# A change to a kernel

A Trainium2 kernel in raw Bass. Each change is traced through the code before it is run; then its result is given, and at the end why.

## The inputs

From the reference program:

~~~python
D_MODEL = 1024
BATCH = 1
SEQ = 256
DEPTH = 1
PLE_DIM = 256
D_FF = 2816
FFN_RES_WEIGHT = 0.5
NORM_EPS = 1e-6
Q_BLOCK = 128
MLA_HEADS = 8
MLA_NOPE = 64
MLA_ROPE = 32
MLA_QK = MLA_NOPE + MLA_ROPE
MLA_V = 64
Q_LORA = 384
KV_LORA = 256
ROPE_BASE = 10000.0
SB_HEADS = 8
SB_HEAD_DIM = 64
SB_WIDTH = SB_HEADS * SB_HEAD_DIM
MLA_WIDTH = MLA_HEADS * MLA_V
COL_CQ = Q_LORA
COL_CKV = KV_LORA
COL_KROPE = MLA_ROPE
COL_SB = 3 * SB_WIDTH
COL_GATES = 2 * D_MODEL
IN_COLS = COL_CQ + COL_CKV + COL_KROPE + COL_SB + COL_GATES
SPLITS = list(np.cumsum([COL_CQ, COL_CKV, COL_KROPE, COL_SB])[:])
DEPTH_2 = 2
N_A_LAYERS = DEPTH_2 // 2
N_B_LAYERS = DEPTH_2 - N_A_LAYERS
N_HEADS = 16
HEAD_DIM = 64
N_KV_GROUPS = 4
HEADS_PER_GROUP = N_HEADS // N_KV_GROUPS
D_FF_2 = 4 * D_MODEL
CONV_WIDTH = 3
CMP_BLOCK = 32
CMP_STRIDE = 16
SEL_BLOCK = 64
SEL_TOP_N = 16
WINDOW = 512
PHI_HIDDEN = 256
N_BUCKETS = 32
MAX_DISTANCE = 128
EPS = 1e-6
NEG_INF = -1e30
FORCED_SCORE = 1e9
def setup_inputs(seed=0):
    out = dict(first_inputs(seed))
    for name, value in second_inputs(seed + 1).items():
        if name != "x":
            out[name + "_2"] = value
    return out
def setup_inputs(seed=0):
    import zlib
    import numpy as np
    out = dict(_drawn_inputs(seed))
    spreads = {}
    factors = {'ffn1_norm': 5.319,
     'mix_norm': 4.787,
     'q_latent_norm': 8.0,
     'kv_latent_norm': 8.0,
     'q_head_norm': 8.0,
     'k_head_norm': 8.0,
     'ffn2_norm': 16.116,
     'ple_norm': 200.0,
     'kv_norm_2': 10.466,
     'cmp_pe_k_2': 200.0,
     'cmp_pe_v_2': 155.781,
     'rel_bias_2': 9.742,
     'norm_mix_2': 3.404,
     'norm_mlp_2': 8.0,
     'p': 5.334,
     'w_ple_gate': 7.445,
     'w_ple_proj': 5.198}
    for name, (base, spread) in spreads.items():
        noise = np.random.default_rng([zlib.crc32(name.encode()), seed]).standard_normal(out[name].shape)
        drawn = base * np.exp(spread * noise) if base else spread * noise
        out[name] = __import__('jax').numpy.asarray(drawn.astype(out[name].dtype))
    for name, factor in factors.items():
        out[name] = (out[name] * factor).astype(out[name].dtype)
    return out
~~~

## The kernel

This version passes the check below. Parts that the changes do not touch are left out, as marked.

~~~python
from contextlib import ExitStack
import numpy as np
import concourse.bass as bass
from concourse import mybir
F32 = mybir.dt.float32
F32R = mybir.dt.float32r
BF16 = mybir.dt.bfloat16
I32 = mybir.dt.int32
ALU = mybir.AluOpType
ACT = mybir.ActivationFunctionType
AX = mybir.AxisListType
P = 128
S = 256
D = 1024
KT = D // P
FF = 2816 // P
MF = 4096 // P // 2
EPS = 1e-6
NEG = -1e30
RING = 3
CH = 2048
HEADS, NOPE, ROPE = 8, 64, 32
QK = NOPE + ROPE
NCMP = S // 16 - 1
NVALID0 = 7
G_HEADS = 16
PAIRS = G_HEADS // 2
LINE = 384
SKEW = LINE + 1
UPDATES = 4
# ... lines 31 to 39 left out
N_CHUNKS = _at
assert N_CHUNKS % RING == 0
NSA_Q = [C[f"nsa_q{j}"] for j in range(4)]
PHI = [C["phi_k"], C["phi_k"] + 1, C["phi_v"], C["phi_v"] + 1]
NSA_Q_BANK = (3, 6, 7, 5)
PHI_BANK = (1, 4)
PLE_GATE = [C["ple_gate0"]] + [C["ple_gate"] + j for j in range(3)]
# ... lines 47 to 60 left out
N_SMALL = _at
# ... lines 62 to 68 left out
N_CONST = _at
ACC, TURN, SUMS = 0, 4, 7
HID = {"ffn1": 0, "ffn2": FF, "mlp0": 2 * FF, "mlp1": 2 * FF + MF}
UPS = {"ffn1": FF, "ffn2": FF, "mlp0": MF, "mlp1": MF}
TILES = {"ffn1": FF, "ffn2": FF, "mlp0": 2 * MF, "mlp1": 2 * MF}
# ... lines 74 to 77 left out
ENDS = {"ffn1": 0, "ffn2": KT - 1}
SLOTS = (2, 0, 1)
DOWN_BANKS = (6, 0, 1, 2, 3, 0, 1, 2)
UPD = {"ffn1": 0, "mix": 8, "ffn2": 12, "ple": 20, "mix0": 24, "mlp0": 28, "kv": 36, "mlp1": 40, "final": 48}
NORMS = ["ffn1", "mix", "c_q", "c_kv", "head", "ffn2", "ple", "mix0", "mlp0", "kv", "mlp1", "final"]
NO = {n: i for i, n in enumerate(NORMS)}
# ... lines 84 to 88 left out
DRAIN = {"latent": 0, "sb": 3, "gates": 7, "conv": 15}
def down_of(stage, i):
    return C[stage] + UPS[stage] + i // 16, i // TILES[stage], i % TILES[stage] == TILES[stage] - 1
class Steps:
    def __init__(self, eng, sem):
        self.eng, self.sem, self.n = eng, sem, 0
    def inc(self, ins):
        ins.then_inc(self.sem, 1)
        self.n = self.n + 1
    def wait(self):
        self.eng.wait_ge(self.sem, self.n)
    def done(self, ins):
        self.inc(ins)
        self.wait()
def program(nc, x_t, p_t, positions, weights, small, consts, rel_bias, bias_rows, bias_skew, out):
    with ExitStack() as ctx:
        def sb(name, shape, dt=F32):
            return ctx.enter_context(nc.sbuf_tensor(name, shape, dt))
        def sem(name):
            return ctx.enter_context(nc.semaphore(name))
        bank = ctx.enter_context(nc.psum_tensor("bank", [P, 8, 512], F32))
# ... lines 110 to 119 left out
        heads = sb("heads", [P, 16, S])
# ... lines 121 to 137 left out
        mv = sb("mv", [P, 2, 512])
# ... lines 139 to 152 left out
        setup = sem("setup")
# ... lines 154 to 164 left out
        r_head, bc_ready, normed, k_raw, kr_ready, kr_done = (
            sem("r_head"), sem("bc_ready"), sem("normed"), sem("k_raw"), sem("kr_ready"), sem("kr_done"))
        m_scores, m_max, m_exp, m_prob, m_pt, m_ptc, m_pv = (
            sem("m_scores"), sem("m_max"), sem("m_exp"), sem("m_prob"), sem("m_pt"), sem("m_ptc"), sem("m_pv"))
        s_z, s_abs, s_min, s_ln, s_l, s_e, s_x, s_a, s_pv = (
            sem("s_z"), sem("s_abs"), sem("s_min"), sem("s_ln"), sem("s_l"), sem("s_e"), sem("s_x"), sem("s_a"),
            sem("s_pv"))
        merged_done = sem("merged_done")
# ... lines 173 to 190 left out
        def col(name, i=0, n=1):
            return par[:, SM[name] + i:SM[name] + i + n]
        def cst(name, n, i=0):
            return con[:, CN[name] + i:CN[name] + i + n]
        ident = cst("ident", P)
        flat = lambda t: t[:, :, :].rearrange("p a b -> p (a b)")
        x_flat, sq_flat, y_flat = flat(x_f), flat(sq), flat(y_f)
        x_hlf = x_hl[:, :, :, :].rearrange("p a b c -> p (a b c)")
        x_hf, x_lf = x_hlf[:, 0:KT * S], x_hlf[:, KT * S:2 * KT * S]
        by_l = lambda ap: ap.rearrange("p (l n) -> p l n", l=16)
        phi_second, phi_sum = second[0:60, 0, :, :], second[0:60, 1, :, :]
        two = lambda ap: ap.rearrange("p (a b) -> p a b", a=2)
        r_two = r_sb[:, :].rearrange("p (a b) -> p a b", a=1).to_broadcast([P, 2, S])
        m_p = [x_flat[:, 384 * i:384 * i + 384] for i in range(2)]
        m_t = [x_flat[:, 768 + 384 * i:1152 + 384 * i] for i in range(2)]
        s_t1 = x_flat[:, 1536:1920]
        s_t2, s_m, s_lm = (sq_flat[:, 384 * i:384 * i + 384] for i in range(3))
        s_p = [sq_flat[:, 1152 + 384 * i:1536 + 384 * i] for i in range(2)]
        v_cmp = mv[:, 0, 0:64]
        c_stat = mv[:, 1, 160:288].rearrange("p (a q h) -> p a q h", a=4, q=2)
        k_cmp = mv[:, 1, 0:64].rearrange("p (j e n) -> p j e n", j=2, e=2)
        nsa_g = mv[:, 1, 64:160].rearrange("p (a b) -> p a b", a=2)
        cmp_hid = sv[:, 0, 0:240].rearrange("p (w k n) -> p w k n", w=2, k=2)
        phi_h = sv[0:60, 1, :].rearrange("p (w n) -> p w n", w=2)
        second_flat = second[:, :, :, :].rearrange("p a b c -> p (a b c)")
        n_far = [x_flat[:, 0:1024], x_flat[:, 1024:2048], second_flat]
        n_own = [flat(t_ab), flat(hid_f), flat(nsa_p)]
        n_stat = [stat[:, 32 * i:32 * i + 32].rearrange("p (m q e b) -> p m q e b", m=4, q=2, e=2)
                  for i in range(3)]
        c_p = y_flat[:, 0:1024].rearrange("p (q t g n) -> p q t g n", q=2, t=4, g=4)
        c_t = y_flat[:, 1024:2048]
        c_n = (NVALID0, NCMP)
        k_rs, kr_cos, kr_sin = t_ab[:, 0, :], hid_f[64:128, 0, :], hid_f[64:128, 1, :]
        q_mult, lat_sq = second[:, 0, 0, :], second[:, 0, 1, :]
        rope_keys, rope_query = rope_tab[:, 0, :], rope_tab[:, 1, :]
        z_bank = (1, 3)
        sb_q, sb_k = y_f[:, 0:4, :], y_f[:, 4:8, :]
        gate = gate_or_bias
        lat_raw = heads[:, 0:5, :]
        n_q, n_ks, n_kw, n_vs, n_vw = heads[:, 0:8, :], heads[:, 8:10, :], heads[:, 10:12, :], heads[:, 12:14, :], heads[:, 14:16, :]
        def gate_parts(s):
            both = w_hi[:, s, 0:KT * P].rearrange("p (k b n) -> p k b n", k=KT, b=2)
            return both[:, :, 0, :], both[:, :, 1, :], raw[:, s, 0:KT * 64].rearrange("p (k n) -> p k n", k=KT)
        def n_parts(k):
            t, e = k // 2, k % 2
            far, own = n_far[t % 3][:, 512 * e:512 * e + 512], n_own[t % 3][:, 256 * e:256 * e + 256]
            return far[:, 0:256], far[:, 256:512], own[:, 0:128], own[:, 128:256]
        def n_scaled(eng, t, q):
            ap, n = (n_own[t % 3], 128) if q == 0 else (n_far[t % 3], 256)
            ap = ap.rearrange("p (e b n) -> p e b n", e=2, b=2)
            fac = n_stat[t % 3][:, 3, q, :, :].rearrange("p e (b n) -> p e b n", n=1).to_broadcast([P, 2, 2, n])
            return eng.tensor_tensor(ap, ap, fac, ALU.mult)
# ... lines 243 to 248 left out
        def _(sp):
# ... lines 250 to 263 left out
            sp.wait_ge(stored, 16 * UPDATES)
        @block.gpsimd
        def _(pool):
            for n, (t, value) in enumerate(((ones[:, :], 1.0), (zeros[:, :], 0.0), (v_pad[:, :, :], 0.0),
                                            (relb[32:33, :], NEG), (rope_query[0:64, :], 1.0))):
                if n >= 1:
                    pool.wait_ge(setup, n)
                nc.gpsimd.memset(t, value).then_inc(setup, 1)
            pool.wait_ge(setup, 5)
            def low(stage):
                b = HID[stage]
                for j in range(UPS[stage]):
                    pool.wait_ge(hid_hi, b + j + 1)
                    if stage in ("ffn1", "ffn2"):
                        at, src = slice(j, j + 1), hid_f[:, 0:1, :]
                    else:
                        at, src = slice(2 * j, 2 * j + 2), hid_f[:, :, :]
                    nc.gpsimd.tensor_tensor(hidden[:, at, 1, :], src, hidden[:, at, 0, :].bitcast(F32),
                                            ALU.subtract).then_inc(hid_lo, 1)
            low("ffn1")
            pool.wait_ge(bias_ready, 1)
            pool.dma_start(bias_rows.ap(), bias_1d[:, :]).then_inc(bias_out, 16)
            pool.wait_ge(bias_out, 16)
            pool.dma_start(bass.AP(tensor=bias_skew, offset=0, ap=[[P * SKEW, G_HEADS], [SKEW, P], [1, LINE]]),
                           bass.AP(tensor=bias_rows, offset=0, ap=[[LINE, G_HEADS], [0, P], [1, LINE]])
                           ).then_inc(bias_out, 16)
            pool.wait_ge(bias_out, 32)
            pool.wait_ge(m_pv, 2 * HEADS)
            pool.dma_start(heads[:, 0:2, :], p_t).then_inc(p_in, 16)
            pool.wait_ge(p_in, 16)
            low("ffn2")
            low("mlp0")
            pool.wait_ge(chunk_used, C["mlp0"] + 2 * MF)
            toeplitz = bass.AP(tensor=bias_skew, offset=P - 1, ap=[[LINE, P], [P * SKEW, G_HEADS], [1, S]])
            pool.dma_start(gate_or_bias[:, :, :], toeplitz).then_inc(bias_in, 16)
            pool.wait_ge(bias_in, 16)
            pool.wait_ge(op_lo, PC["mix1"] + 1)
            nc.gpsimd.memset(blk_k[:, :, :, 60:64].bitcast(F32), 0.0).then_inc(setup, 1)
            nc.gpsimd.memset(blk_v[:, :, :, 60:64].bitcast(F32), 0.0).then_inc(setup, 1)
            pool.wait_ge(op_lo, PC["blk_v"] + 1)
            nc.gpsimd.memset(y_flat[:, 0:1024], 0.0).then_inc(setup, 1)
            for t in range(PAIRS - 1):
                pool.wait_ge(n_fac, t + 1)
                n_scaled(nc.gpsimd, t, 0).then_inc(n_own_done, 1)
                n_scaled(nc.gpsimd, t, 1).then_inc(n_far_done, 1)
            low("mlp1")
        @block.scalar
        def _(act):
            st = Steps(act, act_step)
            def split(c, s, turn):
                act.wait_ge(raw_landed[s], 16 * turn)
                dst, src = w_hi[:, s, :], raw[:, s, :]
                if c is not None and c == C["nsa_gate"]:
                    dst, src = gate_parts(s)[0], gate_parts(s)[2]
                nc.scalar.activation(dst, src, ACT.Copy).then_inc(hi_split, 1)
            def nxt(c):
                if c + RING < N_CHUNKS:
                    act.wait_ge(chunk_used, c + 1)
                    split(c + RING, c % RING, (c + RING) // RING + 1)
            def nxt_in(c0, j, i, step):
                c = c0 + j
                act.wait_ge(chunk_used, i * step + (c + 1))
                split(None, c % RING, i * (step // RING) + (c // RING + 2))
            def hi(dst, src, full_sem=None, full_value=None, free=None):
                if full_sem is not None:
                    act.wait_ge(full_sem, full_value)
                if free is not None:
                    act.wait_ge(chunk_used, free)
                nc.scalar.activation(dst, src, ACT.Copy).then_inc(op_hi, 1)
            def gained_hi(dst, src, name, a, b):
                for t in range(a, b):
                    ins = nc.scalar.activation(dst[:, t - a, :], src[:, t - a, :], ACT.Copy, scale=col(name, t))
                ins.then_inc(op_hi, 1)
            def rsqrt(name, rows=slice(0, P), load=True):
                if load:
                    nc.scalar.preload_act_table_set("natural_log_exp_and_others")
                act.wait_ge(ms_ready, NO[name] + 1)
                st.done(nc.scalar.activation(t_a[rows, :], t_m[rows, :], ACT.Ln))
                nc.scalar.activation(t_exp[rows, :], t_a[rows, :], ACT.Exp, scale=-0.5).then_inc(r0_ready, 1)
# ... lines 343 to 356 left out
            def square(j):
                nc.scalar.activation(sq[:, 2 * j:2 * j + 2, :], h[:, 2 * j:2 * j + 2, :],
                                     ACT.Square).then_inc(sq_ready, 1)
            def norm(name, dst, free=None, chunks=(), last_chunk=None):
                operand(name, dst, free, chunks)
                if last_chunk is not None:
                    nxt(last_chunk)
                rsqrt(name)
            def second_half(stage, n, dst, src):
                nc.scalar.activation(dst, src, ACT.Copy).then_inc(second_out, 1)
# ... lines 367 to 457 left out
            def m_front(hd):
                act.wait_ge(m_max, hd + 1)
                for q in range(2):
                    c = slice(0, 128) if q == 0 else slice(128, 384)
                    o = 4 * (hd % 2) + q
                    nc.scalar.activation(m_p[hd % 2][:, c], m_p[hd % 2][:, c], ACT.Exp, scale=q_scale[:, q, hd:hd + 1],
                                         bias=stat[:, 8 + o:9 + o], accum_out=stat[:, 16 + o:17 + o]).then_inc(m_exp, 1)
            for hd in range(HEADS + 1):
                if hd < HEADS:
                    act.wait_ge(s_z, hd + 1)
                    if hd >= 1:
                        act.wait_ge(s_l, hd)
                    nc.scalar.activation(s_t1, bank[:, z_bank[hd % 2], 0:384], ACT.Abs).then_inc(s_abs, 1)
                    act.wait_ge(s_abs, hd + 1)
                    st.done(nc.scalar.activation(s_t1, s_t1, ACT.Exp, scale=-1.0))
                    nc.scalar.activation(s_t2, s_t1, ACT.Ln, bias=1.0).then_inc(s_ln, 1)
                    m_front(hd)
                if hd >= 1:
                    act.wait_ge(s_x, hd)
                    nc.scalar.activation(s_p[(hd - 1) % 2], s_p[(hd - 1) % 2], ACT.Exp).then_inc(s_a, 1)
                    act.wait_ge(m_pt, hd)
# ... lines 479 to 516 left out
            def conv_turn(i):
                nxt_in(c0, 0, i, 3)
                nxt_in(c0, 1, i, 3)
                act.wait_ge(conv_full, i + 1)
                nc.scalar.activation(y_h[:, bass.ds(i * 2, 2), :], y_f[:, bass.ds(i * 2, 2), :], ACT.Copy).then_inc(op_hi, 1)
                nxt_in(c0, 2, i, 3)
# ... lines 523 to 546 left out
            def phi_gate(w):
                act.wait_ge(chunk_used, PHI[2 * w + 1] + 1)
                nc.scalar.activation(phi_second[:, w, :], bank[64:124, PHI_BANK[w], 0:256], ACT.Copy).then_inc(phi_low, 1)
                act.wait_ge(phi_full, w + 1)
                if w == 1:
                    act.wait_ge(phi_hid, 1)
                nc.scalar.activation(t_exp[0:60, :], phi_sum[:, w, :], ACT.Sigmoid).then_inc(phi_sig, 1)
# ... lines 554 to 560 left out
            def n_exps(k):
                act.wait_ge(n_max, k + 1)
                ns = n_stat[k // 2 % 3]
                for m, ap in enumerate(n_parts(k)):
                    q, e, b = 1 - m // 2, k % 2, m % 2
                    nc.scalar.activation(ap, ap, ACT.Exp, scale=-1.0, bias=ns[:, 1, q, e, b:b + 1],
                                         accum_out=ns[:, 2, q, e, b:b + 1]).then_inc(n_exp, 1)
            def n_copies(t):
                act.wait_ge(n_pt, 2 * t + 1)
                if t >= 2:
                    act.wait_ge(n_pv, t - 1)
                nc.scalar.activation(nsa_t[:, t % 2, 0, 0:512], bank[:, 5, :], ACT.Copy).then_inc(n_ptc, 1)
                if t % 2 == 0:
                    act.wait_ge(n_pt, 2 * t + 2)
                    nc.scalar.activation(nsa_t[:, t % 2, :, 512:768], two(bank[:, 7, :]), ACT.Copy).then_inc(n_ptx, 1)
            def v_in(w):
                act.wait_ge(chunk_used, C["v_att"] + w + 1)
                for t in range(2):
                    nc.scalar.activation((n_vs, n_vw)[w][:, t, :], bank[:, 6 + w, t * 256:t * 256 + 256], ACT.Copy,
                                         scale=r_tok[:, 0, t:t + 1]).then_inc(v_done, 1)
# ... lines 581 to 593 left out
            for t in range(2, PAIRS + 2):
# ... lines 595 to 599 left out
                if t == 2:
                    act.wait_ge(c_pt, 1)
                    nc.scalar.activation(c_t[:, 512:1024], bank[:, 1, :], ACT.Copy).then_inc(c_ptc, 1)
                if t in (5, 7, 9):
                    m = (t - 5) // 2
# ... lines 605 to 611 left out
        def _(dve):
            st = Steps(dve, dve_step)
            V = nc.vector
            def split(s, count):
                dve.wait_ge(hi_split, count)
                V.tensor_tensor(w_lo[:, s, :], raw[:, s, :], w_hi[:, s, :].bitcast(F32), ALU.subtract).then_inc(lo_split, 1)
            def nxt(c):
                if c + RING == C["nsa_gate"]:
                    g_hi, g_lo, g_raw_ = gate_parts(c % RING)
                    dve.wait_ge(hi_split, c + RING + 1)
                    V.tensor_tensor(g_lo, g_raw_, g_hi.bitcast(F32), ALU.subtract).then_inc(lo_split, 1)
                elif c + RING < N_CHUNKS:
                    split(c % RING, c + RING + 1)
            def nxt_in(c0, j, i, step):
                split((c0 + j) % RING, i * step + (c0 + j + RING + 1))
            made = [0]
            def lo(dst, src, hi_part):
                made[0] += 1
                dve.wait_ge(op_hi, made[0])
                V.tensor_tensor(dst, src, hi_part.bitcast(F32), ALU.subtract).then_inc(op_lo, 1)
            def rsqrt(name, ss, width=D, r_out=None, last=None):
                dve.wait_ge(ss_ready, NO[name] + 1)
                V.tensor_scalar(t_m[:, :], ss, 1.0 / width, EPS, ALU.mult, ALU.add).then_inc(ms_ready, 1)
                newton(name, r_out, last)
            def newton(name, r_out, last=None):
                dve.wait_ge(r0_ready, NO[name] + 1)
                st.done(V.tensor_tensor(t_a[:, :], t_exp[:, :], t_exp[:, :], ALU.mult))
                st.done(V.scalar_tensor_tensor(out=t_a[:, :], in0=t_a[:, :], scalar=-0.5, in1=t_m[:, :],
                                               op0=ALU.mult, op1=ALU.mult))
                ins = V.scalar_tensor_tensor(out=r_out, in0=t_a[:, :], scalar=1.5, in1=t_exp[:, :],
                                             op0=ALU.add, op1=ALU.mult)
                if last is None:
                    st.done(ins)
                else:
                    ins.then_inc(last, 1)
            def gained_lo(dst, src, hi_part, name, a, b):
                made[0] += 1
                dve.wait_ge(op_hi, made[0])
                for t in range(a, b):
                    ins = V.scalar_tensor_tensor(out=dst[:, t - a, :], in0=src[:, t - a, :], scalar=col(name, t),
                                                 in1=hi_part[:, t - a, :].bitcast(F32), op0=ALU.mult,
                                                 op1=ALU.subtract)
                ins.then_inc(op_lo, 1)
            def operand_piece(name, d_h, d_l, j):
                assert made[0] == PC[name] + j
                a = slice(2 * j, 2 * j + 2)
                gained_lo(d_l[:, a, :], h[:, a, :], d_h[:, a, :], name, 2 * j, 2 * j + 2)
            def sum_step(name, j):
                dve.wait_ge(sq_ready, SQ[name] + j + 1)
                st.done(V.tensor_tensor(sq[:, 0:2, :], sq[:, 0:2, :], sq[:, 2 * j:2 * j + 2, :], ALU.add))
                if j == 3:
                    V.tensor_tensor(sq[:, 0, :], sq[:, 0, :], sq[:, 1, :], ALU.add).then_inc(sum_ready, 1)
            def sum_tiles(name):
                for j in range(1, 4):
                    sum_step(name, j)
            def update_piece(scale, j):
                hj = h[:, 2 * j:2 * j + 2, :]
                V.scalar_tensor_tensor(out=hj, in0=two(bank[:, ACC + j, :]), scalar=scale, in1=hj, op0=ALU.mult,
                                       op1=ALU.add).then_inc(h_upd, 1)
            def project_out(stage, following, d_h, d_l):
                c = C[stage]
                for j in range(4):
                    dve.wait_ge(chunk_used, c + j + 1)
                    update_piece(1.0, j)
                    if j >= 1:
                        operand_piece(following, d_h, d_l, j - 1)
                    if j < 3:
                        nxt(c + j)
                operand_piece(following, d_h, d_l, 3)
                sum_tiles(following)
                nxt(c + 3)
            def factor(name, bk=SUMS):
                rsqrt(name, bank[:, bk, 0:S], r_out=r_sb[:, :])
# ... lines 685 to 753 left out
            def rope_tables():
                dve.wait_ge(rope_sin, 1)
                st.done(V.tensor_scalar(rope_keys, rope_keys, cst("sign", 1), None, ALU.mult))
                dve.wait_ge(setup, 5)
                V.tensor_copy(rope_query[64:96, :], rope_keys[64:96, :])
                st.done(V.tensor_copy(rope_query[96:128, :], rope_keys[0:32, :]))
                V.scalar_tensor_tensor(out=q_mult, in0=rope_query, scalar=col("q_head"), in1=r_lat[:, 0, :],
                                       op0=ALU.mult, op1=ALU.mult)
            def latent_squares():
                for i, rows in enumerate((slice(0, 64), slice(64, 128))):
                    ins = V.scalar_tensor_tensor(out=lat_sq[rows, :], in0=r_lat[rows, i, :], scalar=1.0 / QK,
                                                 in1=r_lat[rows, i, :], op0=ALU.mult, op1=ALU.mult)
                st.done(ins)
            def rotary_key():
                V.scalar_tensor_tensor(out=kr_cos, in0=k_rs[64:128, :], scalar=col("k_rot")[64:128],
                                       in1=rope_keys[64:128, :], op0=ALU.mult, op1=ALU.mult)
                st.done(V.scalar_tensor_tensor(out=kr_sin, in0=k_rs[0:64, :], scalar=col("k_rot")[0:64],
                                               in1=rope_keys[0:64, :], op0=ALU.mult, op1=ALU.mult))
                V.tensor_tensor(kr_cos, kr_cos, kr_sin, ALU.add).then_inc(kr_ready, 1)
# ... lines 773 to 845 left out
            def keys_in(t):
                b = two(bank[:, 4 + t, :])
                dve.wait_ge(sq_ready, SQ["head"] + t + 6)
                for e in range(2):
                    k = heads[0:NOPE, 8 + 4 * t + e:8 + 4 * t + e + 3:2, :]
                    rows = slice(64 * e, 64 * e + 64)
                    lat = r_lat[rows, 1:2, :].to_broadcast([64, 2, S])
                    V.scalar_tensor_tensor(out=k, in0=b[rows], scalar=col("k_head")[rows], in1=lat, op0=ALU.mult,
                                           op1=ALU.mult).then_inc(qk_raw, 1)
            def normed_keys(p):
                dve.wait_ge(bc_ready, p // 2 + 1)
                y = heads[:, 8 + 2 * p:10 + 2 * p, :]
                V.tensor_tensor(y, y, two(bank[:, key_bank[p], :]), ALU.mult).then_inc(normed, 1)
# ... lines 859 to 870 left out
            for t in range(2):
                V.tensor_scalar(mv[:, t, :], bank[:, 2 + t, :], r_tok[:, 1, t:t + 1], None, ALU.mult).then_inc(qk_raw, 1)
            for p in range(2, 4):
                normed_keys(p)
            def gate_raw(j):
                dve.wait_ge(chunk_used, C["gates"] + j + 1)
                V.tensor_tensor(gate[:, 2 * j:2 * j + 2, :], two(bank[:, 6 + j % 2, :]), r_two,
                                ALU.mult).then_inc(drained, 1)
            def gates_in(j):
                gate_raw(j)
                nxt(C["gates"] + j)
            dve.wait_ge(rq_done, 2)
            for hd in range(HEADS + 1):
                o = 4 * (hd % 2)
                if hd < HEADS:
                    dve.wait_ge(s_z, hd + 1)
                    dve.wait_ge(s_abs, hd + 1)
                    V.tensor_scalar(s_m, bank[:, z_bank[hd % 2], 0:384], -1.0, 0.0, ALU.mult, ALU.min).then_inc(s_min, 1)
                    dve.wait_ge(m_scores, hd + 1)
                    mp = m_p[hd % 2]
                    if hd >= 2:
# ... lines 892 to 898 left out
                    V.tensor_tensor(stat[:, 8 + o:10 + o], stat[:, o:o + 2], q_minus[:, :, hd],
                                    ALU.mult).then_inc(m_max, 1)
                if hd >= 1:
                    dve.wait_ge(s_e, hd)
                    if hd >= 3:
                        dve.wait_ge(s_pv, hd - 2)
                    V.tensor_tensor(s_p[(hd - 1) % 2], bank[:, z_bank[(hd - 1) % 2], 0:384], cst("sb_neg", 384), ALU.add).then_inc(s_x, 1)
                if hd < HEADS:
                    dve.wait_ge(s_ln, hd + 1)
# ... lines 908 to 1022 left out
            def raw_in(w):
                dve.wait_ge(chunk_used, C["kv_raw"] + w + 1)
                V.tensor_tensor(kv_f[w][:, :, :], two(bank[:, TURN + w, :]), r_two, ALU.mult).then_inc(kv_done, 1)
            def blocks(w, halves):
                dve.wait_ge(kv_done, w + 1)
                pe = col("pe_k" if w == 0 else "pe_v", 0, 16)
                for half in halves:
                    for e in range(2):
                        rows = slice(64 * half, 64 * half + 64)
                        src = kv_f[w][64 * e:64 * e + 64, :, :].rearrange("p a (n l) -> p l a n", l=16)
                        dst = y_flat[rows, 960 * w:960 * w + 960].rearrange("p (l g n) -> p l g n", l=16, g=4)
                        V.tensor_tensor(dst[:, :, e:4:2, :], src[:, :, :, half:half + NCMP],
                                        pe[rows, :].rearrange("p (l a n) -> p l a n", a=1, n=1).to_broadcast(
                                            [64, 16, 2, NCMP]), ALU.add).then_inc(blk_ready, 1)
            def keys_in(w):
                dve.wait_ge(chunk_used, C["k_att"] + w + 1)
                V.tensor_tensor((n_ks, n_kw)[w], two(bank[:, (6, 0)[w], :]), r_two, ALU.mult).then_inc(kv_done, 1)
# ... lines 1040 to 1055 left out
            def query(j):
                dve.wait_ge(chunk_used, NSA_Q[j] + 1)
                V.scalar_tensor_tensor(out=n_q[:, 2 * j:2 * j + 2, :], in0=two(bank[:, NSA_Q_BANK[j], :]),
                                       scalar=0.125, in1=r_two, op0=ALU.mult, op1=ALU.mult).then_inc(q_done, 1)
# ... lines 1060 to 1074 left out
            def phi_silu(w):
                dve.wait_ge(phi_low, w + 1)
                V.tensor_tensor(phi_sum[:, w, :], bank[0:60, PHI_BANK[w], 0:256], phi_second[:, w, :],
                                ALU.add).then_inc(phi_full, 1)
                dve.wait_ge(phi_full, w + 1)
                dve.wait_ge(phi_sig, w + 1)
                V.tensor_tensor(phi_h[:, w, :], phi_sum[:, w, :], t_exp[0:60, :], ALU.mult).then_inc(phi_hid, 1)
# ... lines 1082 to 1102 left out
            def n_factors(t):
                ns, at = n_stat[t % 3], 3 * NSA_ORDER[2 * t] + 1
                g = nsa_g[:, :, :].rearrange("p q (e x) -> p q e x", e=4)[:, :, 2 * (t // 4):2 * (t // 4) + 2,
                                                                        at % 12:at % 12 + 2]
                dve.wait_ge(n_exp, 8 * t + 8)
                V.reciprocal(ns[:, 3], ns[:, 2]).then_inc(n_rec, 1)
                dve.wait_ge(n_rec, t + 1)
                V.tensor_tensor(ns[:, 3], ns[:, 3], g, ALU.mult).then_inc(n_fac, 1)
            def n_copies(t):
                dve.wait_ge(n_pt, 2 * t + 2)
                if t >= 2:
                    dve.wait_ge(n_pv, t - 1)
                V.tensor_copy(nsa_t[:, t % 2, 1, 0:512], bank[:, 6, :]).then_inc(n_ptd, 1)
                if t % 2 == 1:
                    V.tensor_copy(nsa_t[:, t % 2, :, 512:768], two(bank[:, 7, :])).then_inc(n_ptx, 1)
            dve.wait_ge(phi_t, 1)
            V.tensor_copy(sv[:, 0, 0:240], bank[:, 0, 0:240]).then_inc(phi_hid, 1)
            query(3)
            n_tops(0)
            n_tops(1)
            dve.wait_ge(phi_mm, 1)
            for e in range(2):
                rows = slice(64 * e, 64 * e + 64)
                src = bank[rows, 0, 256:288].rearrange("p (a b) -> p a b", a=2)
                ins = V.tensor_copy(k_cmp[rows, :, e, 0:NCMP], src[:, :, 0:NCMP])
            ins.then_inc(cmp_done, 1)
            for g in range(4):
                rows = slice(32 * g, 32 * g + NCMP)
                ins = V.tensor_copy(v_cmp[rows, :], bank[rows, 0, 320:384])
            ins.then_inc(cmp_done, 1)
            nxt(NSA_Q[3])
            n_factors(0)
            c_max, c_sum, c_rec, c_fac = (c_stat[:, m, :, :] for m in range(4))
            by_head = lambda ap: ap.rearrange("p (t g) -> p t g", t=4)
            dve.wait_ge(c_scores, 1)
            dve.wait_ge(setup, 8)
            for q in range(2):
                c = c_p[:, q, :, :, 0:c_n[q]]
                first = (159, 31)[q]
                bs = gate_or_bias[:, :, first:256:16].rearrange("p (g t) n -> p t g n", g=4)
                src = bank[:, q, :].rearrange("p (t g n) -> p t g n", t=4, g=4)[:, :, :, 0:c_n[q]]
                st.done(V.tensor_tensor(c, src, bs, ALU.add))
                st.done(V.tensor_reduce(by_head(c_max[:, q, :]), c, AX.X, ALU.max))
                mx = c_max[:, q, :].rearrange("p (t g n) -> p t g n", t=4, n=1).to_broadcast([P, 4, 4, c_n[q]])
                V.tensor_tensor(c, c, mx, ALU.subtract).then_inc(c_sub, 1)
            n_tops(2)
            n_tops(3)
            dve.wait_ge(c_exp, 2)
            for q in range(2):
                c = c_p[:, q, :, :, 0:c_n[q]]
                st.done(V.tensor_reduce(by_head(c_sum[:, q, :]), c, AX.X, ALU.add))
            st.done(V.reciprocal(c_rec, c_sum))
            for q in range(2):
                g0 = nsa_g[:, q, 0:48:3].rearrange("p (g t) -> p t g", g=4)
# ... lines 1157 to 1161 left out
            for t in range(2, PAIRS + 2):
# ... lines 1163 to 1173 left out
                if t == 2:
                    dve.wait_ge(c_pt, 1)
                    V.tensor_copy(c_t[:, 0:512], bank[:, 0, :]).then_inc(c_ptc, 1)
                if t == PAIRS + 1:
                    nxt(C["v_att"] + 1)
# ... lines 1179 to 1194 left out
        def _(pe):
            mm = nc.tensor.matmul
            def product(out_, s, c, m, x, start, stop, **kw):
                mm(out_, w_hi[:, s, c:c + m], x[:, 0, :], start=start, stop=False, **kw)
                mm(out_, w_hi[:, s, c:c + m], x[:, 1, :], start=False, stop=False, **kw)
                return mm(out_, w_lo[:, s, c:c + m], x[:, 0, :], start=False, stop=stop, **kw)
            def wide(out_, s, c, m, x, start, stop):
                kw = dict(skip_group_check=True)
                mm(out_, w_hi[:, s, c:c + m], x, start=start, stop=False, **kw)
                return mm(out_[:, 0:S], w_lo[:, s, c:c + m], x[:, 0, :], start=False, stop=stop, **kw)
            def arrived(count):
                pe.wait_ge(lo_split, count)
# ... lines 1207 to 1221 left out
            def two_pairs(c, banks, x, pieces, cut, between=None):
                n = NP[pieces]
                for a, b in ((0, cut), (cut, n)):
                    for j in range(2):
# ... lines 1226 to 1235 left out
                        if b == n:
                            last.then_inc(chunk_used, 1)
                            if j == 0 and between is not None:
                                between()
            def up(s, slot, x, pieces=None, first=False):
                if pieces is None:
                    for t in range(2):
# ... lines 1243 to 1272 left out
            def sum_squares(count, bk=SUMS, tile=0):
                pe.wait_ge(sum_ready, count)
                mm(bank[:, bk, 0:S], ones[:, :], sq[:, tile, :], start=True, stop=True).then_inc(ss_ready, 1)
            def transposed_factors(c, *srcs):
                pe.wait_ge(r_ready, c)
                for n, src in enumerate(srcs):
                    for t in range(2):
                        ins = nc.tensor.transpose(bank[:, SUMS, 256 * n + P * t:256 * n + P * t + P],
                                                  src[:, P * t:P * t + P], ident)
                ins.then_inc(rt_mm, 1)
# ... lines 1283 to 1308 left out
            def project(name, banks, x, piece, waits=None):
                for j, bk in enumerate(banks):
                    c = C[name] + j
                    arrived(c + 1)
                    if waits is not None and waits[j] is not None:
                        pe.wait_ge(drained, waits[j])
                    pair(c % RING, bk, x, piece if j == 0 else None).then_inc(chunk_used, 1)
            pe.wait_ge(setup, 4)
            feed_forward("ffn1", x_hl, 1)
            project("latent", [TURN], x_hl, "mix")
# ... lines 1319 to 1321 left out
            mm(bank[0:16, 6, 0:384], relb[:, :], con[0:33, CN["bucket"]:CN["bucket"] + 384], start=True,
               stop=True).then_inc(bias_mm, 1)
            for j in range(1, 3):
                c = C["latent"] + j
# ... lines 1326 to 1353 left out
            last.then_inc(k_raw, 1)
            kw = dict(skip_group_check=True)
            for hd in range(8):
                if hd % 2 == 0:
                    pe.wait_ge(sq_ready, SQ["head"] + hd // 2 + 2)
                rows = slice(32 * (hd % 2), 32 * (hd % 2) + 32)
                mm(bank[rows, SUMS, 0:S], cst("pick", 32, 31 - hd // 2), sq[:, hd, :], start=hd < 2, stop=hd >= 6, **kw)
            pe.wait_ge(sq_ready, SQ["head"] + 7)
            for o in range(4):
                rows = slice(64 + 32 * (o % 2), 96 + 32 * (o % 2))
                mm(bank[rows, SUMS, 0:S], cst("pick_two", 32, 31 - 2 * (o // 2)), x_f[:, o, :], start=o < 2, stop=o >= 2, **kw)
            mm(bank[:, SUMS, S:2 * S], con[64:96, CN["of_keys"]:CN["of_keys"] + P], x_f[64:96, 4, :], start=True,
               stop=True, **kw).then_inc(ss_ready, 1)
            pe.wait_ge(qk_raw, 2)
            tokens(s, lambda t: bank[:, 2 + t, :], 512, (3, 4), y_hl, [512, D + 512], True,
                   True).then_inc(chunk_used, 1)
            def gate_steps(a, b):
                for n in range(a, b):
# ... lines 1372 to 1383 left out
            def key_factors(first):
                for e in range(2):
                    for p in (first, first + 1):
                        at = 64 + 32 * (p % 2)
                        one = CN["ident"] + at + 2 * (p // 2) + e
                        row = con[at:at + 32, one:one + 1].to_broadcast([32, P])
                        ins = mm(bank[:, key_bank[p], e * S:e * S + S], row, t_b[at:at + 32, :], start=True, stop=True, **kw)
                ins.then_inc(bc_ready, 1)
            gate_steps(0, 8)
            pe.wait_ge(r_head, 1)
            for t in range(2):
                ins = nc.tensor.transpose(bank[:, 0, P * t:P * t + P], t_b[:, P * t:P * t + P], ident)
            ins.then_inc(rq_mm, 1)
            pe.wait_ge(qk_raw, 8)
            key_factors(0)
            gate_steps(8, 16)
            pe.wait_ge(rq_done, 2)
            pe.wait_ge(normed, 1)
            for hd in range(HEADS + 1):
                if hd < HEADS:
                    if hd >= 1:
                        pe.wait_ge(m_max, hd)
                    if hd == 1:
                        pe.wait_ge(normed, 4)
                    q, k = heads[:, hd, :], heads[:, 8 + hd, :]
                    mm(bank[:, 0, 0:128], q[:, 0:128], k[:, 0:128], start=True, stop=True)
                    mm(bank[:, 0, 128:384], q[:, 128:256], k, start=True, stop=True).then_inc(m_scores, 1)
                    if hd >= 2:
                        pe.wait_ge(s_x, hd - 1)
                    z = bank[:, z_bank[hd % 2], :]
                    r = slice(64 * (hd % 2), 64 * (hd % 2) + 64)
                    q, k = sb_q[r, hd // 2, :], sb_k[r, hd // 2, :]
                    mm(z[:, 0:256], k[:, 0:128], q, start=True, stop=False, **kw)
                    mm(z[:, 256:384], k[:, 128:256], q[:, 128:256], start=False, stop=False, **kw).then_inc(s_z, 1)
                if hd == 0:
                    pe.wait_ge(qk_raw, 10)
                    key_factors(2)
                    gate_steps(16, 32)
                if hd >= 1:
                    g = hd - 1
                    r = slice(64 * (g % 2), 64 * (g % 2) + 64)
                    pe.wait_ge(s_l, g + 1)
                    e = bank[:, z_bank[g % 2], :]
                    mm(e[:, 0:384], cst("tri", P), s_lm, start=False, stop=False, **kw)
                    mm(e[:, 128:256], ones[:, :], s_lm[:, 256:384], start=False, stop=True, **kw).then_inc(s_e, 1)
                    pe.wait_ge(m_prob, g + 1)
                    if g >= 1:
                        pe.wait_ge(m_ptc, g)
                    mp, b2 = m_p[g % 2], bank[:, 2, :]
                    for blk in range(3):
                        ins = nc.tensor.transpose(b2[:, blk * P:blk * P + P], mp[:, blk * P:blk * P + P], ident)
                    ins.then_inc(m_pt, 1)
                    gate_steps(gate_at[g], gate_at[g + 1])
                    cols = slice(g * 64, g * 64 + 64)
                    ob = 4 + g // 2 % 2
                    pe.wait_ge(m_ptc, g + 1)
# ... lines 1440 to 1443 left out
                    os, sp_ = bank[64 - 64 * (g % 2):128 - 64 * (g % 2), ob, S:2 * S], s_p[g % 2]
                    mm(om, mv[:, 0, cols], mt[:, 0:256], start=True, stop=False, **kw)
                    mm(os, sv[:, 0, cols], sp_[:, 0:256], start=True, stop=False, **kw)
                    mm(om[:, 128:256], mv[:, 1, cols], mt[:, 256:384], start=False, stop=True, **kw).then_inc(m_pv, 2)
                    mm(os[:, 128:256], sv[:, 1, cols], sp_[:, 256:384], start=False, stop=True, **kw).then_inc(s_pv, 1)
            gate_steps(124, 128)
            for half in range(2):
# ... lines 1451 to 1497 left out
            T = nc.tensor.transpose
            kw = dict(skip_group_check=True)
            def query(j):
                c = NSA_Q[j]
                arrived(c + 1)
                pair(c % RING, NSA_Q_BANK[j], y_hl, "mix1" if j == 0 else None).then_inc(chunk_used, 1)
            def n_score(t):
# ... lines 1505 to 1507 left out
                def piece(e, o, tok, keys):
                    r = slice(64 * e, 64 * e + 64)
                    return mm(o, n_q[r, t, tok], heads[r, keys[0], keys[1]], start=True, stop=True, **kw)
                q0, q1 = slice(0, 128), slice(128, 256)
                sel, win = (8 + j, slice(0, 256)), (10 + j, slice(0, 256))
                near = (slice(8 + j, 12, 2), slice(0, 128))
                piece(0, bank[:, 4, 0:256], q0, near).then_inc(n_near, 1)
                piece(1, bank[:, 3, 0:256], q1, sel)
# ... lines 1516 to 1529 left out
                        pe.wait_ge((n_ptc, n_ptd)[e], t)
                        pe.wait_ge(n_ptx, t)
                    a, b = bank[:, 5 + e, :], bank[:, 7, 256 * e:256 * e + 256]
                    T(a[:, 0:128], s0, ident)
                    T(a[:, 128:256], s1[:, 0:128], ident)
                    T(a[:, 256:384], w0, ident)
                    T(a[:, 384:512], w1[:, 0:128], ident)
                    T(b[:, 0:128], s1[:, 128:256], ident)
                    T(b[:, 128:256], w1[:, 128:256], ident).then_inc(n_pt, 1)
            def n_out(t):
                pe.wait_ge(n_ptc, t + 1)
                pe.wait_ge(n_ptd, t + 1)
                pe.wait_ge(n_ptx, t + 1)
                if t >= 4 and t % 2 == 0:
                    pe.wait_ge(op_lo, PC["o_nsa"] + t // 2 - 1)
                for part in range(5):
                    for e in range(2):
                        grp = 2 * (t // 4) + e
                        cols, own = slice(64 * grp, 64 * grp + 64), slice(32 * grp, 32 * grp + NCMP)
                        nt = nsa_t[:, t % 2, e, :]
                        o = bank[64 * e:64 * e + 64, t // 2 % 2, (t % 2) * S:(t % 2) * S + S]
                        if part == 0:
                            mm(o, n_vs[:, 0, cols], nt[:, 0:256], start=True, stop=False, **kw)
                        elif part == 1:
                            mm(o, n_vw[:, 0, cols], nt[:, 256:512], start=False, stop=False, **kw)
                        elif part == 2:
                            mm(o, v_cmp[own, :], c_t[own, (t % 4) * S:(t % 4) * S + S], start=False, stop=False, **kw)
                        elif part == 3:
                            mm(o[:, 128:256], n_vs[:, 1, cols], nt[:, 512:640], start=False, stop=False, **kw)
                        else:
                            ins = mm(o[:, 128:256], n_vw[:, 1, cols], nt[:, 640:768], start=False, stop=True, **kw)
                ins.then_inc(n_pv, 1)
            query(0)
            c = C["nsa_gate"]
            arrived(c + 1)
            for k in range(KT):
                both = w_hi[:, c % RING, P * k:P * k + P]
                mm(bank[:, 2, 0:S], both, y_h[:, k, :], start=k == 0, stop=False)
                last = mm(bank[:, 2, 0:S], both, y_l[:, k, :], start=False, stop=k == KT - 1)
            last.then_inc(chunk_used, 1)
            pe.wait_ge(kv_done, 3)
            query(1)
            pe.wait_ge(g_raw, 1)
            for t in range(2):
                ins = T(bank[:, 5, 48 * t:48 * t + 48], t_a[0:48, P * t:P * t + P],
                        con[0:48, CN["ident"]:CN["ident"] + 48])
            ins.then_inc(g_tr, 1)
            def compress(w):
                pe.wait_ge(op_lo, PC["blk_k"] + w + 1)
                for half in range(2):
                    c = PHI[2 * w + half]
                    arrived(c + 1)
                    for l in range(8):
                        o = bank[:, PHI_BANK[w], 0:256]
                        both = (blk_k, blk_v)[w][:, 8 * half + l, :, :].rearrange("p a b -> p (a b)")
                        wh, wl = (t[:, c % RING, l * 256:l * 256 + 256] for t in (w_hi, w_lo))
                        mm(o, both, wh, start=half == 0 and l == 0, stop=False)
                        last = mm(o, both, wl, start=False, stop=half == 1 and l == 7)
                    last.then_inc(chunk_used, 1)
            pe.wait_ge(setup, 7)
            compress(0)
            query(2)
# ... lines 1592 to 1603 left out
            for g in range(4):
                e = g % 2
                for k in range(2):
                    at = 256 + (g // 2) * 16
                    mm(bank[64 * e:64 * e + 64, 0, at:at + NCMP],
                       col("phi_k2", k * 64, 64), cmp_hid[:, 0, k, g * NCMP:(g + 1) * NCMP],
                       start=k == 0, stop=k == 1, **kw)
# ... lines 1611 to 1615 left out
            def value(w):
                c = C["v_att"] + w
                arrived(c + 1)
                tokens(c % RING, lambda t: bank[:, 6 + w, t * 256:t * 256 + 256], 256, range(KT), x_hl, 0, True,
                       True).then_inc(chunk_used, 1)
            pe.wait_ge(q_done, 3)
            value(0)
# ... lines 1623 to 1655 left out
NSA_ORDER = [(2 * (t // 4) + e) * 4 + t % 4 for t in range(8) for e in range(2)]
def make_constants():
    c = np.zeros((P, N_CONST), np.float32)
    def put(name, a, row=0):
        c[row:row + a.shape[0], CN[name]:CN[name] + a.shape[1]] = a
# ... lines 1661 to 1691 left out
    def add(a):
        a = a.reshape(P, -1)
        n = -(-a.shape[1] // CH) * CH
        a = np.concatenate([a, np.zeros((P, n - a.shape[1]), np.float32)], 1)
        chunks.extend(a[:, k:k + CH] for k in range(0, n, CH))
    def rows(a, kt=None):
        return a.reshape(-1, P, a.shape[1]).transpose(1, 0, 2)
    def pairs(a):
        for n in range(0, a.shape[1], 256):
            add(rows(a[:, n:n + 256]))
    def down(w_out):
        n = w_out.shape[0] // P
        add(w_out.reshape(n, P, KT, P).transpose(1, 2, 0, 3))
    def ffn(w_in, w_out):
        n = FF * P
        for f in range(FF):
            add(rows(np.concatenate([w_in[:, f * P:f * P + P], w_in[:, n + f * P:n + f * P + P]], 1)))
        down(w_out)
    def mlp(w1, w2):
        for j in range(MF):
            add(rows(w1[:, 256 * j:256 * j + 256]))
        down(w2)
# ... lines 1714 to 1771 left out
    def put(name, a):
        s[:a.shape[0], SM[name]:SM[name] + a.shape[1]] = a
# ... lines 1774 to 1787 left out
def kernel(**inputs):
# ... lines 1789 to 1802 left out
    aps = {k: nc.dram_tensor(k, a.shape, mybir.dt.from_np(a.dtype), kind="ExternalInput").ap()
           for k, a in arrays.items()}
    bias_rows = nc.dram_tensor("bias_rows", (16, 384), F32)
    bias_skew = nc.dram_tensor("bias_skew", (G_HEADS, P * SKEW), F32)
    out = nc.dram_tensor("out_t", (P, KT, S), F32, kind="ExternalOutput").ap()
# ... lines 1808 to 1812 left out
~~~

## The check

Each version is built for the chip and then run in the instruction-level simulator with its race detector on. The run must end, and the outputs must be finite and agree with the reference within bounds. A version can fail by a data race, a semaphore race, a deadlock, NaN or inf, wrong values, a read of memory that it has not written, or a refusal by the build. The simulator fills memory that was never written with NaN and refuses most reads of bytes that still belong to an earlier tile. The race detector takes semaphore waits and drains, with what follows from them, as order. Queue order serves between TensorE's matmuls and transposes, except in the row-tile case below; on another engine it does not order a compute instruction's write after an earlier compute instruction's read, whatever the distance. It also counts as data races, when nothing orders them, two engines on one PSUM bank and 32-partition quadrant, reads included; two matmuls from different row tiles of one tiling mode into one bank and quadrant; and two Pool instructions in which different Q7 cores both read or both write the same 16 partitions, the cores being counted from each operand's start partition. A wait on an engine's compute instruction covers its earlier compute instructions. Most reads of SBUF or PSUM bytes last written under another tensor's name are refused, padding included.

## Change 1, to the kernel above

~~~diff
--- before.py
+++ after.py
@@ -206,7 +206,7 @@
         s_t1 = x_flat[:, 1536:1920]
         s_t2, s_m, s_lm = (sq_flat[:, 384 * i:384 * i + 384] for i in range(3))
         s_p = [sq_flat[:, 1152 + 384 * i:1536 + 384 * i] for i in range(2)]
-        v_cmp = mv[:, 0, 0:64]
+        v_cmp = mv[:, 0, 0:256]
         c_stat = mv[:, 1, 160:288].rearrange("p (a q h) -> p a q h", a=4, q=2)
         k_cmp = mv[:, 1, 0:64].rearrange("p (j e n) -> p j e n", j=2, e=2)
         nsa_g = mv[:, 1, 64:160].rearrange("p (a b) -> p a b", a=2)
@@ -301,6 +301,7 @@
             nc.gpsimd.memset(blk_k[:, :, :, 60:64].bitcast(F32), 0.0).then_inc(setup, 1)
             nc.gpsimd.memset(blk_v[:, :, :, 60:64].bitcast(F32), 0.0).then_inc(setup, 1)
             pool.wait_ge(op_lo, PC["blk_v"] + 1)
+            nc.gpsimd.memset(v_cmp, 0.0).then_inc(setup, 1)
             nc.gpsimd.memset(y_flat[:, 0:1024], 0.0).then_inc(setup, 1)
             for t in range(PAIRS - 1):
                 pool.wait_ge(n_fac, t + 1)
@@ -1126,16 +1127,17 @@
                 src = bank[rows, 0, 256:288].rearrange("p (a b) -> p a b", a=2)
                 ins = V.tensor_copy(k_cmp[rows, :, e, 0:NCMP], src[:, :, 0:NCMP])
             ins.then_inc(cmp_done, 1)
+            dve.wait_ge(setup, 8)
             for g in range(4):
                 rows = slice(32 * g, 32 * g + NCMP)
-                ins = V.tensor_copy(v_cmp[rows, :], bank[rows, 0, 320:384])
+                ins = V.tensor_copy(v_cmp[rows, 64 * g:64 * g + 64], bank[rows, 0, 320:384])
             ins.then_inc(cmp_done, 1)
             nxt(NSA_Q[3])
             n_factors(0)
             c_max, c_sum, c_rec, c_fac = (c_stat[:, m, :, :] for m in range(4))
             by_head = lambda ap: ap.rearrange("p (t g) -> p t g", t=4)
             dve.wait_ge(c_scores, 1)
-            dve.wait_ge(setup, 8)
+            dve.wait_ge(setup, 9)
             for q in range(2):
                 c = c_p[:, q, :, :, 0:c_n[q]]
                 first = (159, 31)[q]
@@ -1401,13 +1403,8 @@
             pe.wait_ge(normed, 1)
             for hd in range(HEADS + 1):
                 if hd < HEADS:
-                    if hd >= 1:
-                        pe.wait_ge(m_max, hd)
                     if hd == 1:
                         pe.wait_ge(normed, 4)
-                    q, k = heads[:, hd, :], heads[:, 8 + hd, :]
-                    mm(bank[:, 0, 0:128], q[:, 0:128], k[:, 0:128], start=True, stop=True)
-                    mm(bank[:, 0, 128:384], q[:, 128:256], k, start=True, stop=True).then_inc(m_scores, 1)
                     if hd >= 2:
                         pe.wait_ge(s_x, hd - 1)
                     z = bank[:, z_bank[hd % 2], :]
@@ -1415,6 +1412,11 @@
                     q, k = sb_q[r, hd // 2, :], sb_k[r, hd // 2, :]
                     mm(z[:, 0:256], k[:, 0:128], q, start=True, stop=False, **kw)
                     mm(z[:, 256:384], k[:, 128:256], q[:, 128:256], start=False, stop=False, **kw).then_inc(s_z, 1)
+                    if hd >= 1:
+                        pe.wait_ge(m_max, hd)
+                    q, k = heads[:, hd, :], heads[:, 8 + hd, :]
+                    mm(bank[:, 0, 0:128], q[:, 0:128], k[:, 0:128], start=True, stop=True)
+                    mm(bank[:, 0, 128:384], q[:, 128:256], k, start=True, stop=True).then_inc(m_scores, 1)
                 if hd == 0:
                     pe.wait_ge(qk_raw, 10)
                     key_factors(2)
@@ -1545,7 +1547,7 @@
                 for part in range(5):
                     for e in range(2):
                         grp = 2 * (t // 4) + e
-                        cols, own = slice(64 * grp, 64 * grp + 64), slice(32 * grp, 32 * grp + NCMP)
+                        cols = slice(64 * grp, 64 * grp + 64)
                         nt = nsa_t[:, t % 2, e, :]
                         o = bank[64 * e:64 * e + 64, t // 2 % 2, (t % 2) * S:(t % 2) * S + S]
                         if part == 0:
@@ -1553,7 +1555,7 @@
                         elif part == 1:
                             mm(o, n_vw[:, 0, cols], nt[:, 256:512], start=False, stop=False, **kw)
                         elif part == 2:
-                            mm(o, v_cmp[own, :], c_t[own, (t % 4) * S:(t % 4) * S + S], start=False, stop=False, **kw)
+                            mm(o, v_cmp[:, cols], c_t[:, (t % 4) * S:(t % 4) * S + S], start=False, stop=False, **kw)
                         elif part == 3:
                             mm(o[:, 128:256], n_vs[:, 1, cols], nt[:, 512:640], start=False, stop=False, **kw)
                         else:
~~~

### Trace

**1. Hunks in order.**
- `v_cmp` widens from `mv[:, 0, 0:64]` to `mv[:, 0, 0:256]`.
- Pool gains `memset(v_cmp, 0.0)` incrementing `setup`, ahead of the `y_flat` memset.
- DVE gains `wait_ge(setup, 8)` before the four `v_cmp` copies, which now go to columns `64 * g`; the later wait becomes `setup, 9`.
- In the head loop, PE issues the z products (banks 1, 3; `s_z`) before the bank 0 scores (`m_scores`), and the `m_max` wait moves with the scores.
- `n_out` part 2 contracts over 128 partitions instead of 15.

**2. Does the wider v_cmp overlap a live view?** `c_stat`, `k_cmp` and `nsa_g` are all in `mv[:, 1, ...]`; index 0 bytes 0 to 1023 carry only `v_cmp` among the printed views. The earlier content is the head values, last read by `mm(om, mv[:, 0, cols], ...)`. Pool has already executed `pool.wait_ge(m_pv, 2 * HEADS)`: eight increments of 2 give 16, and the last comes after head 7's index 0 read. The memset over those bytes is ordered.

**3. Setup counts.** Five initial memsets give 5, `blk_k` 6, `blk_v` 7, `v_cmp` 8, `y_flat` 9. PE's `wait_ge(setup, 7)` still means the two block memsets. DVE's 8 is met by `v_cmp`, its 9 by `y_flat`. Could 8 be met by another increment? All come from Pool in sequence, and a wait on an engine's compute instruction covers its earlier compute instructions. Both new neighbours start at partition 0, so each core keeps its own 16 partitions; their bytes are disjoint. SBUF fp32 memset is legal on Pool.

**4. Can DVE block at setup 8?** Pool needs `op_lo >= PC["blk_v"] + 1`, which DVE must produce earlier. DVE arrives here after `phi_mm`; compress(1) on PE waits for `op_lo` at `PC["blk_k"] + 2`. The call of compress(1) is in an omitted stretch, but `phi_silu(1)` needs PHI chunk 3, and `phi_t` precedes this point. Pool's preceding wait is also needed for PE's setup 7. No cycle appears.

**5. Copies.** g=0 writes rows 0..14, columns 0..63; g=1 rows 32..46, columns 64..127; g=3 rows 96..110, columns 192..255. Source and destination partitions match. The memset is ordered before by setup 8, and `cmp_done` on the last copy carries both onward to PE.

**6. Is the 128-row product the same sum?** For t=0, e=1: grp=1, `cols` 64..127. In those columns only rows 32..46 of `v_cmp` are nonzero; the rest are memset zeros. For t=7, e=1: grp=3, columns 192..255, rows 96..110. The 15-row sum remains, plus zero times the other rows of `c_t`.

**7. Are those other c_t rows written and finite?** `c_t[:, 0:512]` and `c_t[:, 512:1024]` are copied over all partitions from banks 0 and 1. The transposes are in omitted lines. Their source `c_p` has 4 × 32 slots per q and t; unused slots (7..31 for q=0, 15..31 for q=1) are zeroed by the `y_flat` memset, now covered by setup 9. The other groups' slots are the same probabilities already consumed elsewhere. Zero times these is zero. Operands are both fp32, K=128, M=64, N=256 within bank halves.

**8. Head loop, z writes without the m_max wait.** hd=0: no wait existed between the two products, so none is lost. hd=1: bank 3 was read by the `mv` drain (`qk_raw` 10, waited in hd=0) and possibly by key normalisation; `normed, 4` still stands before z. hd=2: bank 1 needs `s_x >= 1`, the DVE's last read of z(0); ACT's Abs of z(0) precedes through DVE's `s_abs` wait. hd=7: `s_x >= 6` covers z(5) in bank 3 likewise.

**9. Did anything rely on s_z implying scores or m_max?** DVE waits `m_scores, hd + 1` separately before touching bank 0. Its early write of `s_m` follows `s_abs, hd + 1`, which ACT raises only after `s_l, hd`, later on DVE than m_max hd. The `stat` maxima are rewritten after `m_scores`, and PE still waits `m_max, hd` before that. ACT's `m_front` waits `m_max`. Bank 0 overwrite remains behind `m_max, hd`.

**10. Deadlock in the new order.** hd=1: z needs nothing from DVE's hd=1; the scores need m_max 1, produced from m_scores 1. hd=4: z needs s_x 3, which needs s_e 3, issued in PE's trip 3. hd=7 needs s_x 6 from trip 6. Each wait points backwards.

**11. Weighing.** No fault is met. The riskiest new access is part 2's read of all `c_t` and `v_cmp` rows; the `v_cmp` memset with `dve.wait_ge(setup, 8)` and the full-partition `c_t` copies close it. Residual doubt lies in the omitted transposes and `c_ptc` waits. The forecast is a pass.

Verdict before the run: it passes the check (chance of passing: 88 in 100).

### Result

The version passed the check. It also gave the right result on a Trainium2 chip.

## Why change 1 passed

A near version failed with a data race:

~~~text
PsumBankConflict: PSUM bank conflict (core 0): PE WRITE(bank) and the earlier DVE READ(bank) both use PSUM bank 3, partitions 0-31, and nothing orders them: the earlier instruction is DVE instruction #266 and engine PE is only synchronized with DVE instructions through #264.
Prior Instruction I-2652 : DVE TensorTensor wait:S[bc_ready]>=2 out=[dt.float32@heads_set+3584:[[4096, 128], [1, 512]]] in=[dt.float32@heads_set+3584:[[4096, 128], [1, 512]], dt.float32@bank_set+1536:[[4096, 128], [1, 512]]] op=AluOpType.mult  update:S[normed]++1
[cut]
~~~

From that version to this one:

~~~diff
--- before.py
+++ after.py
@@ -1404,4 +1404,6 @@
             for hd in range(HEADS + 1):
                 if hd < HEADS:
+                    if hd == 1:
+                        pe.wait_ge(normed, 4)
                     if hd >= 2:
                         pe.wait_ge(s_x, hd - 1)
@@ -1413,6 +1415,4 @@
                     if hd >= 1:
                         pe.wait_ge(m_max, hd)
-                    if hd == 1:
-                        pe.wait_ge(normed, 4)
                     q, k = heads[:, hd, :], heads[:, 8 + hd, :]
                     mm(bank[:, 0, 0:128], q[:, 0:128], k[:, 0:128], start=True, stop=True)
~~~

The move puts PE's z products ahead of `pe.wait_ge(m_max, hd)` and the bank 0 scores. The tight spot is trip hd=1: `z_bank = (1, 3)` sends z to bank 3. DVE reads that bank in `normed_keys`, `V.tensor_tensor(y, y, two(bank[:, key_bank[p], :]), ALU.mult)`. The line that holds is `if hd == 1: pe.wait_ge(normed, 4)`, placed before the z products.

The near version had that wait after them, just before the scores. Its message names DVE instruction #266 reading `bank_set+1536`, which is 3 × 512, so bank 3. It writes `heads_set+3584`, which is 14 × 256, so `heads[:, 14:16, :]`, p=3, the fourth `normed` increment. PE was synchronized only through #264, likely the second `mv` drain, covered by `pe.wait_ge(qk_raw, 10)`; the PE write is likely the first z product of hd=1.

The rule, from the check and the message: a PE write and a DVE read of one bank and quadrant need an order. The Trainium skill's PSUM page says such an overlap raises `PSUM_COLLISION` on the chip.

The `v_cmp` widening holds because `dve.wait_ge(setup, 8)` follows the zeroing memset, and `cmp_done` comes after the copies.

The trace in hindsight. The forecast was right. Step 8 decided it: it placed `normed, 4` before z at hd=1 and gave bank 3 as the bank at stake. 

Recounted: eight increments of 2 give 16 for `m_pv`; `setup` reaches 8 at the `v_cmp` memset and 9 at `y_flat`; unused `c_p` slots are 7..31 and 15..31; s_x 6 covers z(5) in bank 3.

Step 8's "possibly by key normalisation" was open because `key_bank` is left out; the near version's message settles it, for p=3. Steps 4 and 7 rested on left-out lines: the call of compress(1) and the transposes into banks 0 and 1. The simulator pass settles those doubts for the checker, and the chip run gave the right result.

To carry over. When PE matmuls move ahead of others in a loop, check for each trip which engines last read the PSUM bank they now write first, and that the wait covering those reads moved in front of them, waits of a single trip like `normed, 4` included.
